# A change to a kernel

A Trainium2 kernel in raw Bass. Each change is traced through the code before it is run; then its result is given, and at the end why.

## The inputs

From the reference program:

~~~python
D_MODEL = 1024
BATCH = 1
SEQ = 512
DEPTH = 2
GRID_W = 64
CTX_LEN = 256
HEAD_DIM = 64
GROUP_W = D_MODEL // 4
N_HEADS = GROUP_W // HEAD_DIM
N_KV_HEADS = N_HEADS // 2
GQ = N_HEADS // N_KV_HEADS
KV_W = N_KV_HEADS * HEAD_DIM
IN_W = 5 * GROUP_W + 2 * (GROUP_W + 2 * KV_W)
SHORT_CONV = 3
CONF_CONV = 31
WINDOW = 128
Q_BLOCK = 128
N_EXPERTS = 16
EXPERT_FF = D_MODEL
CAPACITY_FACTOR = 2
ROPE_THETA = 10000.0
EPS = 1e-6
DEPTH_2 = 1
GDN_HEADS = 4
GDN_HEAD_DIM = 128
GDN_WIDTH = GDN_HEADS * GDN_HEAD_DIM
CONV_WIDTH = 4
CHUNK = 64
SWA_HEADS = 8
SWA_HEAD_DIM = 64
SWA_WIDTH = SWA_HEADS * SWA_HEAD_DIM
DILATED_CONFIGS = ((128, 1), (512, 4), (2048, 16))
BAND_BLOCK = 128
MIX_WIDTH = GDN_WIDTH + SWA_WIDTH
IN_SIZES = (3 * GDN_WIDTH, GDN_WIDTH, GDN_HEADS, GDN_HEADS, SWA_WIDTH, SWA_WIDTH, SWA_WIDTH)
IN_COLS = sum(IN_SIZES)
IN_SPLITS = tuple(int(c) for c in np.cumsum(IN_SIZES)[:-1])
D_FF = 2816
FFN_CONV_WIDTH = 3
RMS_EPS = 1e-6
L2_EPS = 1e-6
def setup_inputs(seed=0):
    out = dict(first_inputs(seed))
    for name, value in second_inputs(seed + 1).items():
        if name != "x":
            out[name + "_2"] = value
    return out
def setup_inputs(seed=0):
    import zlib
    import numpy as np
    out = dict(_drawn_inputs(seed))
    spreads = {}
    factors = {'ada_b': 2.932,
     'norm1_g': 6.313,
     'norm2_g': 6.537,
     'conv_b_b': 64.0,
     'conv_ln_g': 200.0,
     'conv_ln_b': 200.0,
     'sink': 8.0,
     'q_norm_g': 57.565,
     'k_norm_g': 179.969,
     'final_g': 4.461,
     'ln1_2': 3.564,
     'gdn_norm_2': 6.349,
     'ln2_2': 11.122,
     'ln_f_2': 21.485}
    for name, (base, spread) in spreads.items():
        noise = np.random.default_rng([zlib.crc32(name.encode()), seed]).standard_normal(out[name].shape)
        drawn = base * np.exp(spread * noise) if base else spread * noise
        out[name] = __import__('jax').numpy.asarray(drawn.astype(out[name].dtype))
    for name, factor in factors.items():
        out[name] = (out[name] * factor).astype(out[name].dtype)
    return out
~~~

## The kernel

This version passes the check below. Parts that the changes do not touch are left out, as marked.

~~~python
import numpy as np
import concourse.bass as bass
from concourse import mybir
from contextlib import ExitStack
F32 = mybir.dt.float32
F32R = mybir.dt.float32r
U32 = mybir.dt.uint32
ALU = mybir.AluOpType
ACT = mybir.ActivationFunctionType
AX = mybir.AxisListType
D = 1024
NRING = 3
# ... lines 13 to 21 left out
V_LN1, V_LN2, V_CQ, V_FC = V_L + 2 * V_LN, V_L + 2 * V_LN + 8, V_L + 2 * V_LN + 16, V_L + 2 * V_LN + 64
NVEC = V_FC + 66
R_GDN, R_SINK, R_QK = 0, 128, 136
# ... lines 25 to 30 stand in the diff
        self.sem, self.n, self.at, self.sure = sem, 0, {}, False
    def __call__(self, *names):
        self.n += 1
        for name in names:
            name = name if isinstance(name, tuple) else (name,)
            assert self.at.get(name, self.n) == self.n, name
            self.at[name] = self.n
        return 1
    def __getitem__(self, name):
        name = name if isinstance(name, tuple) else (name,)
        return self.at[name] if self.sure else self.at.get(name, 1)
# ... lines 42 to 49 left out
class Ring:
    def __init__(self, slots, freed):
        self.slots, self.freed, self.i = slots, freed, -1
    def take(self, *free):
        self.i += 1
        k, before = self.slots[self.i % len(self.slots)], {}
# ... lines 56 to 59 left out
        return k, [(done.sem, n) for done, n in before.items()]
# ... lines 61 to 69 left out
def weight_steps():
    loads, steps, laid = [], [], {}
    def add(name, lead, row, nk, col, w, mode):
        if mode == "f":
            halves = [(0, 8, c, min(256, w - c)) for c in range(0, w, 256)]
        else:
            halves = [(k, min(4, nk - k), 0, w) for k in range(0, nk, 4)]
        for k0, nj, c0, cw in halves:
            ld = dict(name=name, lead=lead, row=row + 128 * k0, col=col + c0, nj=nj, cw=cw, at=laid.get(name, 0),
                      steps=[], slots=(0, 1, 2))
            laid[name] = ld["at"] + 128 * nj * cw
            loads.append(ld)
            if mode == "raw":
                parts = [(None, k0, nj, 0)]
            elif mode == "f":
                parts = [((slice(0, 8), slice(c, min(c + 128, cw))), 0, 8, c0 + c) for c in range(0, cw, 128)]
            else:
                parts = [((slice(j, j + 2), slice(0, cw)), k0 + j, 2, 0) for j in range(0, nj, 2)]
            for part, kk, n, cc in parts:
                st = dict(i=len(steps), load=len(loads) - 1, raw=mode == "raw", part=part, k0=kk, n=n, c0=cc)
                ld["steps"].append(st)
                steps.append(st)
# ... lines 92 to 95 left out
    for l in range(2):
        first, start = len(loads), len(steps)
        for c0, cw in ((768, 512), (0, 512), (512, 256)):
# ... lines 99 to 118 left out
        if l == 1:
            for ld in loads[first + 1:wide]:
                ld["slots"] = (0, 1, 2, 3)
        for ld in loads[wide:]:
            ld["slots"] = (7, 8, 9, 4, 5, 6, 10, 0, 1, 2, 3) if l else (4, 5, 6, 8, 3, 12, 13, 9, 11, 1, 2, 0)
        for ld in loads[wide - (4 if l else 3):]:
            ld["expert"] = True
        if l == 0:
            last = len(loads)
            ada(1, LATE)
            for ld in loads[last:]:
# ... lines 130 to 136 stand in the diff
    add("w_in2", (), 0, 8, 1536, 512, "k")
    third, mix = len(loads), len(steps)
    for half in (0, 512):
        for k0 in (512, 0) if half == 0 else (0, 512):
            add("w_out2", (), k0, 4, half, 512, "k")
    for r0, r1 in FFN:
        for c0 in range(r0, r1, 512):
            for wt in ("w_gate2", "w_up2"):
                add(wt, (), 0, 8, c0, min(512, r1 - c0), "f")
        for half in (0, 512):
            add("w_down2", (), r0, (r1 - r0) // 128, half, 512, "k")
    for ld in loads[third:]:
        ld["slots"] = (0, 1, 2, 3)
    for st in steps[mix:mix + LOOK + 1]:
# ... lines 151 to 154 left out
    for ld in loads:
# ... lines 156 to 159 left out
        ld.update(slot=k, n=count[k], before=last.get(k), after=split if k in (4, 5, 6, 10) else None)
# ... lines 161 to 165 left out
        for st in ld["steps"]:
# ... lines 167 to 173 left out
    next(ld for ld in loads if ld["slot"] == NRING)["rows"] = True
    next(ld for ld in loads if ld["slot"] == NRING and ld["lead"][0])["sums"] = True
    next(ld for ld in loads[third:] if ld["slot"] == NRING)["scratch"] = True
# ... lines 177 to 198 left out
def attention_plan(l, need_ctx):
    T = 6
    items = [(m, t, h) for m in range(2) for t in range(T if need_ctx else 4) for h in (0, 2, 1, 3)]
    parts = [0, 1] if need_ctx else [0]
    units = [(0, u) for u in range(4, 12)] + [(1, u) for u in EARLY] if need_ctx else []
    plan, keys, now = [], [], [0]
# ... lines 205 to 316 left out
def experts_plan(need_ctx):
    T = 6 if need_ctx else 4
    plan, late, work = [], [], []
# ... lines 320 to 431 left out
def second_plan():
    plan = []
    later = [("col", n, c) for n in ("qb", "kb") for c in range(4)] + [("tok", n, k) for n in ("vb", "z") for k in (0, 2, 4, 6)]
    units = (4, 5, 6, 7, 0, 1, 2, 3)
    for k, piece in enumerate(later):
        if 0 < k <= 8:
            plan.append(("sum", k - 1, units[k - 1]))
        if k < 8:
            plan.append(("square", k, units[k], units[k - 2]))
        plan.append(piece)
# ... lines 442 to 448 stand in the diff
            plan += [("turn", k - 5, 4), ("values", k - 5)]
        if k == 9:
            plan.append(("eg",))
# ... lines 452 to 483 left out
            plan.append(chunks.pop(0))
    assert not chunks
# ... lines 486 to 492 stand in the diff
        def sem(name):
            return es.enter_context(nc.semaphore(name))
# ... lines 495 to 497 left out
        RT_W = sb("ROUTER", 128, 2, 8, 32)
        X = sb("X", 128, 6, D)
        RING = sb("RING", 128, NRING, 2048)
        with nc.sbuf_tensor("WHL", [128, 2, NQ, 1024], F32R) as WHL:
            WH, WL = WHL[:, 0, :, :], WHL[:, 1, :, :]
# ... lines 503 to 506 left out
        SM = sb("SM", 128, 512)
# ... lines 508 to 513 left out
        with nc.sbuf_tensor("AS", [128, 15360], F32R) as AS:
# ... lines 515 to 529 left out
        rows_in, mask_in, bias_in = sem("rows_in"), sem("mask_in"), [sem(f"bias_in{i}") for i in range(2)]
        weights_in = [sem(f"weights_in{i}") for i in range(NRING + 11)]
        P, A, V, G = Done(pe), Done(act), Done(dve), Done(pool)
        N_CONSTS = 16 * 3
        def ar(off, *dims):
            return shaped(AR, off, dims)
        def rf(off, *dims):
            return shaped(RF, off, dims)
        def asp(off, *dims):
            return shaped(AS, off, dims)
# ... lines 540 to 546 stand in the diff
            return weights_at[ld["name"]][ld["at"]:ld["at"] + 128 * n].rearrange("(p n) -> p n", n=n)
        def landing(ld):
            if ld["slot"] < NRING:
# ... lines 550 to 554 left out
            else:
                b = (rf(8192, 2048), rf(10240, 2048), ar(4096, 2048), rf(6144, 2048), ar(2048, 2048),
# ... lines 557 to 560 left out
        def halves(st):
            nj, cw = st["n"], st["part"][1].stop - st["part"][1].start
            h, lo = WH[:, st["q"], 0:nj * cw], WL[:, st["q"], 0:nj * cw]
            return h.rearrange("p (j n) -> p j n", j=nj), lo.rearrange("p (j n) -> p j n", j=nj)
        where = {}
        def held(*key):
            k = where.get(key, (0,))
            return PS[:, 512 * k[0]:512 * k[-1] + 512]
# ... lines 569 to 628 left out
        GX, GC = ar(0, 1024), ar(1024, 1024)[0:64, :]
# ... lines 630 to 632 left out
        CD, CE = [rf(8704, 512), rf(9216, 512)], [rf(9728, 512), ar(10688, 512)]
        HTH2, HTL2 = rr(0, 8, 512), rr(4096, 8, 512)
        XG, HN2, JUNK = ar(0, 4, 1024), ar(4096, 4, 1024), [ar(8192 + 1024 * t, 1024) for t in range(4)]
        KTOK, VTOK = ar(0, 4, 4, 128), ar(2048, 4, 4, 128)
        C = ar(4096, 12, 512)
# ... lines 638 to 646 stand in the diff
        BIAS = [ar(14336, 512), ar(14848, 512)]
        UU, TT_, AT, AQ = rf(0, 4, 512), rf(2048, 4, 512), rf(4096, 4, 512), rf(6144, 4, 512)
        WS = [XS[:, 512 * i:512 * i + 512] for i in range(4)]
        CMS = [CON[:, C_ROPE:C_ROPE + 512], TM0, TM1, ROW[:, R_QK:R_QK + 512]]
        AZ, RESET = TM0[0:4, :], TM1[0:4, :]
        SQ = [CMS[0], CMS[3]]
        BC, GCC, EG, KDC = (SM[:, 16 * i:16 * i + 16] for i in (8, 9, 10, 11))
        DL = SM[:, 192:208].rearrange("p (h t) -> p h t", t=4)
        RW, NWT = ar(8192, 4, 4, 128), ar(6144, 4, 512)
# ... lines 656 to 670 left out
        def sync(e):
# ... lines 672 to 675 left out
            for ld in loads:
                if "consts" in ld:
                    e.dma_start(CON[:, C_MP:NCONST], consts[:, C_MP:NCONST]).then_inc(consts_in, 16)
                    e.dma_start(ROW[:, :], rows.to_broadcast([128, NROW])).then_inc(consts_in, 16)
                    e.dma_start(SM[0:4, 500:502], heads).then_inc(consts_in, 16)
                if "router" in ld:
                    for l in range(2):
                        e.dma_start(RT_W[:, l, :, :], router[l].rearrange("(j p) e -> p j e", p=128)).then_inc(router_in, 16)
# ... lines 684 to 699 left out
                if ld["before"] is not None:
                    for st in ld["before"]["steps"]:
                        if st["raw"]:
                            e.wait_ge(pe, P["w", st["i"]])
                        elif st["pool"]:
                            e.wait_ge(pool, G["lo", st["i"]])
                        else:
                            e.wait_ge(dve, V["lo", st["i"]])
# ... lines 708 to 723 left out
        def tensor(e):
            todo, freed = iter(steps), {}
            every = Ring([(i,) for i in range(8)], freed)
            def bank(ring, key, *free):
                k, before = ring.take(*free)
                for s, n in before:
                    e.wait_ge(s, n)
                where[key] = k
                return held(*key)
            def weights():
# ... lines 734 to 738 left out
                if st["pool"]:
                    e.wait_ge(pool, G["lo", st["i"]])
                else:
                    e.wait_ge(dve, V["lo", st["i"]])
# ... lines 743 to 780 left out
            def project(l, need_ctx):
# ... lines 782 to 785 left out
                for f, s, t0, n in order:
                    if f not in got:
                        got[f] = weights()
                    st, h, lo = got[f]
# ... lines 790 to 808 left out
                for m in range(2):
                    for t in range(6):
                        where["pm", l, m, t] = None
                    for _ in range(4):
                        st, h, lo = weights()
# ... lines 814 to 840 left out
            def turn_keys(ring, l, m, t, need_ctx):
# ... lines 842 to 844 left out
                if m:
                    e.wait_ge(pool, G["rt", l, m, t])
# ... lines 847 to 857 left out
            def attend(l, need_ctx):
# ... lines 859 to 864 left out
                for what, *k in plans[l][0]:
# ... lines 866 to 920 left out
                    elif what == "values":
# ... lines 922 to 924 left out
                        at = [blocks_of(l, i - 1 + r, m, t) for r in range(2)]
# ... lines 926 to 946 left out
            def route(l, need_ctx):
                T = 6 if need_ctx else 4
# ... lines 949 to 1094 left out
            def columns(names, fresh=None, ring=every):
                for c, name in enumerate(names):
                    st, h, lo = weights()
# ... lines 1098 to 1154 left out
            def between():
                flow, rule = Ring([(i,) for i in range(4)], freed), Ring([(i,) for i in range(4, 8)], freed)
                mix_steps = {}
                for what, *k in plan2:
# ... lines 1159 to 1184 left out
                    elif what == "scalars":
                        o = bank(rule, ("scalars",), (V, ("scalars",)))
                        e.wait_ge(dve, V["g",])
                        turned(o, 4, [BR[:, z] for z in tiles4], ("br",))
                        turned(o[:, 16:32], 4, [GR[:, z] for z in tiles4], ("scalars",))
# ... lines 1190 to 1196 stand in the diff
                        for z in tiles4:
# ... lines 1198 to 1204 stand in the diff
                        for z in tiles4:
                            ins = e.matmul(o[:, z], C[:, 4 + h, z], C[:, h, z], start=True, stop=True)
                        ins.then_inc(pe, P(("kq", h)))
# ... lines 1208 to 1212 left out
                    elif what == "cm":
                        n, h = k
                        o = bank(rule, ("cm", n, h), (A, ("ws", n, h)))
                        e.wait_ge(pool, G["cm", n, h])
# ... lines 1217 to 1235 left out
                    elif what == "nw":
# ... lines 1237 to 1239 left out
                        e.wait_ge(pool, G["rw", 3])
# ... lines 1241 to 1257 left out
                    elif what == "out":
                        t, = k
                        z, vn = tiles4[t], VNS[t % 2]
                        if t < 3:
                            o = bank(rule, ("ds", t), (V, ("state", t)))
                            e.wait_ge(act, A["vnew", t])
                            e.wait_ge(pool, G["kdec", t])
# ... lines 1265 to 1291 left out
            for l in range(2):
# ... lines 1293 to 1300 left out
                if need_ctx:
                    for n, u in enumerate(LATE):
                        for q in range(2):
                            ada(every, 1, u, q)
                        if n:
                            ada(every, 1, LATE[n - 1], 3)
                    ada(every, 1, LATE[-1], 3)
# ... lines 1308 to 1320 stand in the diff
                for n in range(4 * (1 - half), 8 - 4 * half, 2):
                    turn = 4 * (1 - half)
                    tokens(every, ("mix2", half), V, 8, n, lambda j: YH2[(j + turn) % 8], lambda j: YL2[(j + turn) % 8])
            tokens(every, ("mix2", 1), V, 8, 4, lambda j: YH2[j], lambda j: YL2[j], 4, 2)
# ... lines 1325 to 1338 left out
        def scalar(e):
            todo = iter(ahead)
            def weights():
                for st in next(todo):
# ... lines 1343 to 1354 left out
                    e.activation(h, load_buffer(ld)[:, js, cs], ACT.Copy).then_inc(act, A(("hi", st["i"])))
            def ada(l, u, q):
                if q < 2:
                    weights()
                elif q == 2:
# ... lines 1360 to 1362 left out
                    e.activation(ROW4, held("ada", l, u), ACT.Copy).then_inc(act, A(("adarow", l, u)))
            def preload(fn, c):
                e.activation(SM[0:1, c:c + 1], CON[0:1, C_ONE:C_ONE + 1], fn)
            def square(dst, key, t, src, c):
                e.activation(dst, src[:, t, :], ACT.Square, accum_out=SM[:, c + t:c + t + 1]).then_inc(act, A(("ss", key, t)))
            def root(key, t, c):
                e.wait_ge(dve, V["ms", key, t])
                e.activation(SM[:, c + t:c + t + 1], SM[:, c + t:c + t + 1], ACT.Sqrt).then_inc(act, A(("rms", key, t)))
# ... lines 1371 to 1438 left out
            def roots(l, need_ctx):
# ... lines 1440 to 1443 left out
                e.activation(SM[:, 16:52], SM[:, 16:52], ACT.Sqrt).then_inc(act, A(("drms", l)))
# ... lines 1445 to 1458 left out
            def attend(l, need_ctx):
# ... lines 1460 to 1464 left out
                for what, *k in plans[l][0]:
# ... lines 1466 to 1481 left out
                    elif what == "halve":
                        z = slice(0, 768 if need_ctx else 512)
                        e.wait_ge(dve, V["gated", l, 1 if need_ctx else 0, 1])
                        for j in range(2):
                            e.activation(YHI[j][:, z], YT[:, j, z], ACT.Copy).then_inc(act, A(("yhi", l, j)))
# ... lines 1487 to 1505 left out
                    elif what == "flip":
# ... lines 1507 to 1512 left out
                        e.activation(ETB[i % 4][:, 0:n1], held("eT", l, i)[:, 0:n1], ACT.Copy).then_inc(act, A(("eT", l, i)))
# ... lines 1514 to 1526 left out
                    elif what == "values":
# ... lines 1528 to 1531 left out
                        e.activation(SHARE[i // 2 % 2], held("pv", l, i)[:, 128:256], ACT.Copy).then_inc(act, A(("pv", l, i)))
                A.at["attended", l] = A.n
            def mix_out(l):
                z = slice(0, 512 if l else 768)
                e.wait_ge(dve, V["attended", l])
                for j in range(2, 8):
                    src = YT[:, j, z] if j < 4 else YT2[:, j - 4, z]
                    e.activation(YHI[j][:, z], src, ACT.Copy).then_inc(act, A(("yhi", l, j)))
# ... lines 1540 to 1545 left out
            def route(l, need_ctx):
                T = 6 if need_ctx else 4
# ... lines 1548 to 1555 left out
                e.activation(PARTS[:, 0:512], held("parts", l, 0), ACT.Copy).then_inc(act, A(("parts", l, 0)))
# ... lines 1557 to 1560 left out
            def experts(l, need_ctx):
                T, n_ = (6, 96) if need_ctx else (4, 64)
                for what, *k in plans[l][1]:
# ... lines 1564 to 1583 left out
                    elif what == "low2":
# ... lines 1585 to 1587 left out
                        e.activation(CU[n % 2][0:32, :], CT[n % 2][32:64, :], ACT.Copy).then_inc(act, A(("low2", l, n)))
# ... lines 1589 to 1604 left out
                    elif what == "result":
# ... lines 1606 to 1616 left out
                        elif stage == 1:
                            e.wait_ge(dve, V["downB", l, ex, half])
                            e.activation(CE[i % 2][0:32, :], CD[i % 2][32:64, :], ACT.Copy).then_inc(act, A(("dn2", l, i)))
# ... lines 1620 to 1633 left out
                    elif what == "route":
# ... lines 1635 to 1639 left out
                        e.activation(st[:, 0:512], held("route", l, g, 0), ACT.Copy).then_inc(act, A(("route", l, g, 0)))
# ... lines 1641 to 1661 left out
            def attend2(i):
# ... lines 1663 to 1684 left out
                if 0 <= i - 4 < n_items:
                    h, qt = heads2[i - 4]
                    if h % 2 and qt == 3:
                        e.wait_ge(pe, P["ybT", h // 2])
                        e.activation(YBT[:, h // 2, :], held("ybT", h // 2), ACT.Copy).then_inc(act, A(("ybT", h // 2)))
            def between():
                for what, *k in plan2:
                    if what == "col":
# ... lines 1693 to 1695 left out
                        e.activation((QB if name == "qb" else KB)[:, c, :], held(name, c), ACT.Copy).then_inc(act, A((name, c)))
                    elif what == "tok":
                        name, n = k
                        weights()
                        for t in range(4 if n == 6 else 0):
                            e.wait_ge(pe, P[name, t])
                            if name == "vb":
                                e.activation(VB[:, t, :], held(name, t), ACT.Copy).then_inc(act, A((name, t)))
# ... lines 1704 to 1716 left out
                    elif what == "turn":
                        t, f0 = k
                        e.wait_ge(pe, P["tok", t, f0])
# ... lines 1720 to 1725 stand in the diff
                    elif what == "decay":
                        h, = k
                        e.wait_ge(dve, V["dec", h])
                        e.activation(WS[h], WS[h], ACT.Exp).then_inc(act, A(("dec", h)))
                        e.wait_ge(pe, P["gb", h])
                        e.activation(CMS[h], held("gb", h), ACT.Exp).then_inc(act, A(("egb", h)))
                    elif what == "kdc":
                        e.activation(KDC, KDC, ACT.Exp).then_inc(act, A(("kdc",)))
                    elif what == "first":
                        h, = k
                        e.wait_ge(pe, P["u0T", h])
                        e.activation(TT_[:, h, :], held("u0T", h), ACT.Copy).then_inc(act, A(("u0T", h)))
                    elif what == "cm":
# ... lines 1739 to 1742 left out
                        e.activation(WS[h], held("cm", n, h), ACT.Copy).then_inc(act, A(("ws", n, h)))
                    elif what == "nw":
                        h, = k
                        e.wait_ge(pe, P["nw", h])
                        e.activation(NWT[:, h, :], held("nw", h), ACT.Copy, scale=-1.0).then_inc(act, A(("nw", h)))
                    elif what == "vnew":
# ... lines 1749 to 1752 left out
                        e.activation(VNS[t % 2], held("vnew", t), ACT.Copy).then_inc(act, A(("vnew", t)))
# ... lines 1754 to 1769 left out
                    elif what == "y2":
# ... lines 1771 to 1776 left out
                        e.activation(YH2[j], YAT[:, j, :] if j < 4 else YBT[:, j - 4, :], ACT.Copy).then_inc(act, A(("y2", j)))
# ... lines 1778 to 1792 left out
            for l in range(2):
                need_ctx = l == 0
                T = 6 if need_ctx else 4
# ... lines 1796 to 1808 left out
                if l:
                    e.wait_ge(pe, P["logits", 1])
                    e.dma_start(FG, frow[0:1, :].to_broadcast([128, D])).then_inc(rows_in, 16)
# ... lines 1812 to 1817 left out
            for half, c in enumerate((28, 0)):
                z = slice(512 * half, 512 * half + 512)
                for t in range(4):
                    e.wait_ge(dve, V["sent", 1, 7, t, half])
                    e.activation(HN2[:, t, z], X[:, t, z], ACT.Square, accum_out=SM[:, c + t:c + t + 1]
# ... lines 1823 to 1825 left out
            for t in range(4):
                e.wait_ge(pool, G["xg", t])
                square(JUNK[t], "2b", t, XG, 16)
                if t:
                    root("2b", t - 1, 20)
                else:
# ... lines 1832 to 1844 stand in the diff
            e.activation(AZ, AZ, ACT.Exp, scale=-1.0).then_inc(act, A(("gexp",)))
            e.wait_ge(dve, V["gone"])
            e.activation(AZ, AZ, ACT.Ln).then_inc(act, A(("gln",)))
            e.activation(SM[0:4, 502:503], SM[0:4, 500:501], ACT.Exp).then_inc(act, A(("alog",)))
# ... lines 1849 to 1854 left out
            e.dma_start(VECY, frow[1:2, :].to_broadcast([128, D])).then_inc(rows_in, 16)
# ... lines 1856 to 1858 left out
            for part, r0, pairs in ffn_plan():
# ... lines 1860 to 1864 left out
                for n, (f, fl) in enumerate(pairs):
# ... lines 1866 to 1869 left out
                    e.activation(GH[:, fl, :], GS[(slot + n) % 6], ACT.Copy).then_inc(act, A(("gh", f)))
# ... lines 1871 to 1877 left out
        def vector(e):
            todo = iter(ahead)
            def weights():
                for st in next(todo):
                    if st["raw"] or st["pool"]:
                        continue
                    h, lo = halves(st)
                    js, cs = st["part"]
                    e.wait_ge(act, A["hi", st["i"]])
                    e.tensor_tensor(lo, load_buffer(loads[st["load"]])[:, js, cs], h.bitcast(F32), ALU.subtract
                                    ).then_inc(dve, V(("lo", st["i"])))
# ... lines 1889 to 1906 left out
            def mean_square(key, t, c=0):
                e.wait_ge(act, A["ss", key, t])
                e.tensor_scalar(SM[:, 6 + t:7 + t], SM[:, t:t + 1], 1.0 / D, EPS, ALU.mult, ALU.add).then_inc(dve, V(("ms", key, t)))
# ... lines 1910 to 1939 left out
            def project(l, need_ctx):
# ... lines 1941 to 1944 left out
                def convolve_some():
                    for s, tap in pieces[:each]:
# ... lines 1947 to 1955 left out
                        else:
                            j, i = tap
                            d, w = j - 15, vb + V_CB + 2 * j + i
                            lo, hi = max(0, -d), min(n, n - d)
# ... lines 1960 to 2018 left out
            def mean_heads(l, need_ctx):
# ... lines 2020 to 2022 left out
                e.tensor_scalar(SM[:, 16:52], SM[:, 16:52], 1.0 / 64, EPS, ALU.mult, ALU.add).then_inc(dve, V(("dms", l)))
# ... lines 2024 to 2079 left out
            def attend(l, need_ctx):
# ... lines 2081 to 2084 left out
                for what, *k in plans[l][0]:
# ... lines 2086 to 2091 left out
                    elif what == "inverse":
                        e.wait_ge(act, A["drms", l])
                        e.reciprocal(SM[:, 16:52], SM[:, 16:52]).then_inc(dve, V(("rinv", l)))
# ... lines 2095 to 2196 left out
            def route(l, need_ctx):
                T = 6 if need_ctx else 4
# ... lines 2199 to 2218 left out
                e.tensor_tensor(a3, l3, mxb, ALU.subtract).then_inc(dve, V(("centred", l)))
# ... lines 2220 to 2243 left out
                for s, t0, n in streams(l)[:2 if need_ctx else 1]:
                    e.wait_ge(pe, P["posT", l, s])
                    e.tensor_copy(ar(6240 + 16 * t0, 16 * n), held("posT", l, s)[:, 0:16 * n]).then_inc(dve, V(("pos", l, s)))
# ... lines 2247 to 2389 left out
            def split2(hi, lo, name, vcol):
                for j in range(8):
                    e.wait_ge(act, A[name, j])
                    e.scalar_tensor_tensor(lo[:, j, :], held(name, j), VEC[:, vcol + j:vcol + j + 1],
                                           hi[:, j, :].bitcast(F32), ALU.mult, ALU.subtract).then_inc(dve, V((name, j)))
# ... lines 2395 to 2422 left out
            def between():
                idb = IDN.unsqueeze(1).to_broadcast([128, 4, 128])
                m0 = CON[:, C_LEV:C_LEV + 128].unsqueeze(1).to_broadcast([128, 4, 128])
                for what, *k in plan2:
# ... lines 2427 to 2440 left out
                    elif what == "unit":
                        i, f = k
                        wk = WS[i % 2]
                        e.wait_ge(act, A["norm2", f])
                        e.reciprocal(wk, wk).then_inc(dve, V())
# ... lines 2446 to 2451 stand in the diff
                    elif what == "decay":
                        h, = k
                        gb = held("gb", h)
                        e.wait_ge(pe, P["gb", h])
                        e.wait_ge(dve, V.n)
                        for t, z in enumerate(tiles4):
                            gc = GCC[:, 4 * t + h:4 * t + h + 1]
                            e.tensor_scalar(WS[h][:, z], gb[:, z], gc, 0.0, ALU.subtract, ALU.min).then_inc(dve, V())
                            names = [("dec", h)] if t == 3 else []
                            e.tensor_tensor(KDC[:, 4 * t + h:4 * t + h + 1], gb[:, 128 * t + 127:128 * t + 128], gc, ALU.subtract
                                            ).then_inc(dve, V(*names))
                    elif what == "head":
# ... lines 2464 to 2466 left out
                        e.wait_ge(pool, G["causal", h])
                        e.tensor_tensor(AT[:, h, :], held("kk", h), WS[h], ALU.mult).then_inc(dve, V(("kkd", h)))
                        e.wait_ge(dve, V.n)
                        e.wait_ge(pe, P["bb", h])
                        e.tensor_tensor(AT[:, h, :], held("bb", h), AT[:, h, :], ALU.mult).then_inc(dve, V(("at", h)))
# ... lines 2472 to 2547 left out
            for l in range(2):
                need_ctx = l == 0
                T = 6 if need_ctx else 4
# ... lines 2551 to 2566 left out
            def norm_scale(t):
# ... lines 2568 to 2571 left out
                e.tensor_scalar(rr_, r2, SM[:, 6 + t:7 + t], None, ALU.mult).then_inc(dve, V())
# ... lines 2573 to 2580 left out
            for t in range(4):
# ... lines 2582 to 2584 left out
                else:
                    e.wait_ge(act, A["rms", "2a", 3])
                    e.reciprocal(SM[:, 6:10], SM[:, 6:10]).then_inc(dve, V())
                e.wait_ge(act, A["ss", "2b", t])
                e.wait_ge(dve, V.n)
                e.tensor_scalar(r2, SM[:, 16 + t:17 + t], r, r, ALU.mult, ALU.mult).then_inc(dve, V())
                e.wait_ge(dve, V.n)
                e.tensor_scalar(r2, r2, 1.0 / D, EPS, ALU.mult, ALU.add).then_inc(dve, V(("ms", "2b", t)))
# ... lines 2593 to 2595 left out
            split2(HTH2, HTL2, "xT", V_LN1)
            for t in range(4):
                e.wait_ge(dve, V["hn", "2b", t])
                e.tensor_scalar(X[:, t, :], XG[:, t, :], SM[:, 6 + t:7 + t], None, ALU.mult).then_inc(dve, V())
            for f in range(12):
                weights()
# ... lines 2602 to 2609 stand in the diff
            e.wait_ge(dve, V.n)
            e.scalar_tensor_tensor(GR, GR, 0.0, AZ, ALU.max, ALU.add).then_inc(dve, V())
            e.tensor_scalar(SM[0:4, 502:503], SM[0:4, 502:503], -1.0, None, ALU.mult).then_inc(dve, V())
            e.wait_ge(dve, V.n)
            e.tensor_scalar(GR, GR, SM[0:4, 502:503], None, ALU.mult).then_inc(dve, V())
            e.wait_ge(mask_in, 32)
            e.wait_ge(dve, V.n)
            e.tensor_tensor_scan(GR, RESET, GR, 0.0, ALU.mult, ALU.add).then_inc(dve, V(("g",)))
# ... lines 2618 to 2622 left out
            for part, r0, pairs in ffn_plan():
# ... lines 2624 to 2629 left out
                for n, (f, fl) in enumerate(pairs):
# ... lines 2631 to 2636 left out
                    e.tensor_tensor(GL[:, fl, :], g_, GH[:, fl, :].bitcast(F32), ALU.subtract).then_inc(dve, V(("gl", f)))
# ... lines 2638 to 2642 left out
        def gpsimd(e):
            todo = iter(ahead)
            def weights(n=1):
                for _ in range(n):
                    for st in next(todo):
                        if st["raw"] or not st["pool"]:
                            continue
                        h, lo = halves(st)
                        js, cs = st["part"]
                        e.wait_ge(act, A["hi", st["i"]])
                        e.tensor_tensor(lo, load_buffer(loads[st["load"]])[:, js, cs], h.bitcast(F32), ALU.subtract
                                        ).then_inc(pool, G(("lo", st["i"])))
            def turn(l, t, need_ctx):
# ... lines 2656 to 2662 left out
                e.tensor_tensor(sv, sv, SSD[:, t, h0:6].unsqueeze(2).to_broadcast([128, 6 - h0, 64]), ALU.mult
                                ).then_inc(pool, G())
                e.wait_ge(pool, G.n)
                e.tensor_tensor(src, src, ROW[:, R_QK + 384 * l + 64 * h0:R_QK + 384 * l + 384], ALU.mult
                                ).then_inc(pool, G())
                e.wait_ge(pool, G.n)
                if t < 4:
                    co = C_ROPE + 128 * t
                    cos = CON[:, co:co + 64].unsqueeze(1).to_broadcast([128, 6, 64])
                    e.tensor_tensor(T1.rearrange("p (h d) -> p h d", d=64), sv, cos, ALU.mult).then_inc(pool, G())
# ... lines 2673 to 2675 left out
                    for b_ in range(2):
                        for a_ in range(2):
                            sn = n5[:, a_, b_, :].unsqueeze(1).to_broadcast([128, 6, 16])
                            e.tensor_tensor(o5[:, :, a_, b_, :], s5[:, :, a_, 1 - b_, :], sn, ALU.mult).then_inc(pool, G())
                e.wait_ge(pool, G.n)
                if t < 4:
# ... lines 2682 to 2684 left out
                    e.tensor_tensor(qo, q1, q2, ALU.add).then_inc(pool, G())
                    e.tensor_tensor(rt[:, 256:384], T1[:, 256:384], T2[:, 256:384], ALU.add
                                    ).then_inc(pool, G(("rt", l, 1, t)))
                    return
                if h0 == 0:
                    q1 = src[:, 0:256].rearrange("p (k g d) -> p k g d", k=2, g=2)
                    qo = rt[:, 0:256].rearrange("p (g k d) -> p k g d", k=2, g=2)
                    e.tensor_copy(qo, q1).then_inc(pool, G())
                e.tensor_copy(rt[:, 256:384], QKV[:, t, 768:896]).then_inc(pool, G(("rt", l, 1, t)))
            weights(8)
            for l in range(2):
# ... lines 2696 to 2703 left out
                for half in range(2):
                    weights(4)
                    for t in range(0, nt, 1 + half):
                        z = slice(512 * half, 512 * half + 512)
                        e.wait_ge(dve, V["mix", l, half, t])
                        e.tensor_tensor(X[:, t, z], X[:, t, z], TMPB[(half * nt + t) % 4], ALU.add
                                        ).then_inc(pool, G(("x", l, half, t)))
# ... lines 2711 to 2737 left out
            for half in range(2):
                z = slice(512 * half, 512 * half + 512)
                for t in range(4):
# ... lines 2741 to 2746 stand in the diff
                return v.rearrange("p (t h) -> p t h", h=4)[:, t, :].unsqueeze(2).to_broadcast([128, 4, 128])
            for what, *k in plan2:
                if what in ("col", "tok", "early"):
                    weights()
                elif what == "values":
# ... lines 2752 to 2754 left out
                    e.tensor_tensor(VTOK[:, t, :, :], VTOK[:, t, :, :], by_token(BC, t), ALU.mult).then_inc(pool, G())
                elif what == "keys":
                    t, = k
                    e.wait_ge(act, A["tok", t, 4])
                    e.tensor_tensor(RW[:, t, :, :], KTOK[:, t, :, :], by_token(BC, t), ALU.mult).then_inc(pool, G())
                    e.wait_ge(pool, G.n)
                    e.wait_ge(act, A["eg",])
                    e.tensor_tensor(RW[:, t, :, :], RW[:, t, :, :], by_token(EG, t), ALU.mult).then_inc(pool, G(("rw", t)))
                elif what == "kdec":
                    t, = k
                    e.wait_ge(act, A["kdc",])
                    e.tensor_tensor(KTOK[:, t, :, :], KTOK[:, t, :, :], by_token(KDC, t), ALU.mult).then_inc(pool, G(("kdec", t)))
                elif what == "causal":
# ... lines 2768 to 2770 left out
                    e.tensor_tensor(d3, d3, cau, ALU.mult).then_inc(pool, G(("causal", h)))
                elif what == "mask":
# ... lines 2773 to 2778 left out
                    e.tensor_tensor(CMS[h].rearrange("p (t i) -> p t i", i=128),
                                    AT[:, h, :].rearrange("p (t i) -> p t i", i=128), mk, ALU.mult
                                    ).then_inc(pool, G(("cm", n, h)))
# ... lines 2782 to 2802 left out
def tables():
# ... lines 2804 to 2817 left out
    ang = np.concatenate([a_r, a_r, a_c, a_c], -1).astype(f)
    cos, sin = np.cos(ang).astype(f), np.sin(ang).astype(f)
    sgn = np.concatenate([-np.ones(16), np.ones(16)] * 2).astype(f)
# ... lines 2821 to 2823 left out
    for s in range(7):
        b = 1 << s
        m = (q // (2 * b) == k // (2 * b)) & ((k // b) % 2 == 1) & ((q // b) % 2 == 0)
# ... lines 2827 to 2835 stand in the diff
        dist = 128 * (3 - b) + q - k
        cnt = np.zeros((128, 128))
        for window, dil in ((128, 1), (512, 4), (2048, 16)):
            cnt += (dist >= 0) & (dist % dil == 0) & (dist <= window)
        for h in range(8):
            s = 2.0 ** -(h + 1.0)
            bias[h, :, 128 * b:128 * b + 128] = np.where(cnt > 0, 8.0 * (np.log(np.maximum(cnt, 1)) - s * dist), NEG)
    return con, hc, bias
def as_loaded(weights):
    out = {name: np.empty(a.size, np.float32) for name, a in weights.items()}
    for ld in weight_steps()[0]:
        nj, cw, name = ld["nj"], ld["cw"], ld["name"]
        block = weights[name][ld["lead"]][ld["row"]:ld["row"] + 128 * nj, ld["col"]:ld["col"] + cw]
        out[name][ld["at"]:ld["at"] + 128 * nj * cw] = block.reshape(nj, 128, cw).transpose(1, 0, 2).reshape(-1)
    return out
def kernel(**inputs):
    import concourse.bacc as _bacc
    from concourse.bass_utils import run_bass_kernel_spmd as _run
    g = {n: np.asarray(a) for n, a in inputs.items()}
    def col(a):
        return np.reshape(a, (-1, 128)).T
# ... lines 2857 to 2861 left out
    rows = [g["gdn_norm_2"][0], g["sink"][0], g["sink"][1]]
    for l in range(2):
        rows += [g["q_norm_g"][l]] * 4 + [g["k_norm_g"][l]] * 2
# ... lines 2865 to 2874 stand in the diff
        "vecs": np.concatenate(cols, 1), "rows": np.concatenate(rows)[None, :],
        "frow": np.stack([g["final_g"], g["ln_f_2"]]),
        "heads": np.stack([g["a_log_2"][0], g["dt_bias_2"][0]], 1),
        "consts": con, "hconst": hc, "bias": bias,
# ... lines 2879 to 2885 stand in the diff
    feeds, args = {}, []
    for n, a in arrays.items():
        a = np.ascontiguousarray(a)
        feeds[f"in_{n}_dram"] = a
        args.append(nc.dram_tensor(f"in_{n}_dram", a.shape, mybir.dt.from_np(a.dtype), kind="ExternalInput").ap())
    args.append(nc.dram_tensor("out_0_dram", (512, D), F32, kind="ExternalOutput").ap())
    program(nc, *args)
    r = _run(nc, [feeds], core_ids=[0])
    return r.results[0]["out_0_dram"].reshape(1, 512, D)
~~~

## The check

Each version is built for the chip and then run in the instruction-level simulator with its race detector on. The run must end, and the outputs must be finite and agree with the reference within bounds. A version can fail by a data race, a semaphore race, a deadlock, NaN or inf, wrong values, a read of memory that it has not written, or a refusal by the build. The simulator fills memory that was never written with NaN and refuses most reads of bytes that still belong to an earlier tile.

## Change 1, to the kernel above

~~~diff
--- before.py
+++ after.py
@@ -25,6 +25,7 @@
 NROW = R_QK + 768
 C_ID, C_ONE, C_MP, C_MN, C_IOTA, C_ROPE, C_LEV, C_CAU = 0, 128, 256, 384, 512, 576, 1088, 1984
 C_TOK = 2112
+BG_W = 36
 NCONST = C_TOK + 6
 class Done:
     def __init__(self, sem):
@@ -130,7 +131,7 @@
                 ld["slots"] = (1, 2, 8, 4, 5, 6)
     for c0 in (0, 512, 1024):
         add("w_in2", (), 0, 8, c0, 512, "f")
-    add("w_in2", (), 0, 8, 2048, 8, "f")
+    add("w_bg2", (), 0, 8, 0, BG_W, "f")
     for c0 in (2056, 2568):
         add("w_in2", (), 0, 8, c0, 512, "f")
     add("w_in2", (), 0, 8, 3080, 512, "k")
@@ -442,7 +443,7 @@
         if 0 < k <= 8:
             plan.append(("unit", k - 1, units[k - 1]))
         if k == 3:
-            plan.append(("scalars",))
+            plan += [("scalars",), ("rowhalves",)]
         if 1 <= k <= 4:
             plan.append(("turn", k - 1, 8))
         if 5 <= k <= 8:
@@ -486,7 +487,7 @@
     plan += [("y2", 4), ("y2", 5), ("y2", 6), ("y2", 7), ("out", 3), ("early",), ("flip", 2), ("mix", 0, 0), ("gate", 3), ("mix", 0, 1), ("mix", 0, 2), ("flip", 3), ("mix", 0, 3)]
     return plan + [("mix", 2, t) for t in range(4)] + [("y2", j) for j in range(4)]
 def program(nc, vecs, rows, frow, heads, consts, hconst, bias, x, ctxt, ada_w, w_in, w_out, router,
-            w_gate, w_up, w_down, w_in2, w_out2, w_gate2, w_up2, w_down2, out):
+            w_gate, w_up, w_down, w_in2, w_bg2, w_out2, w_gate2, w_up2, w_down2, out):
     with ExitStack() as es:
         def sb(name, *shape):
             return es.enter_context(nc.sbuf_tensor(name, list(shape), F32))
@@ -540,7 +541,7 @@
         def rr(off, *dims):
             return shaped(RR, off, dims)
         loads, steps, ahead = weight_steps()
-        weights_at = dict(ada_w=ada_w, w_in=w_in, w_out=w_out, w_gate=w_gate, w_up=w_up, w_down=w_down, w_in2=w_in2,
+        weights_at = dict(ada_w=ada_w, w_in=w_in, w_out=w_out, w_gate=w_gate, w_up=w_up, w_down=w_down, w_in2=w_in2, w_bg2=w_bg2,
                           w_out2=w_out2, w_gate2=w_gate2, w_up2=w_up2, w_down2=w_down2)
         def in_dram(ld):
             n = ld["nj"] * ld["cw"]
@@ -638,9 +639,10 @@
         Z = ar(10240, 4, 512)
         VB = ar(12288, 4, 512)
         QB, KB = rf(8192, 4, 512), rf(10240, 4, 512)
-        HSEL = RT_W[0:4, :, :, :].rearrange("p a b c -> p (a b c)")
+        HSEL = RT_W[0:36, :, :, :].rearrange("p a b c -> p (a b c)")
         FG = VECY
         BR, GR = VECY[0:4, 0:512], VECY[0:4, 512:1024]
+        GSP, BSP, HSP = (asp(o, 512)[0:36, :] for o in (10240, 10752, 11264))
         WF, XS = WIDE[:, :, :].rearrange("p a b -> p (a b)"), X[:, 4:6, :].rearrange("p a b -> p (a b)")
         EB2, ET2, SB2 = ([WF[:, 1024 * i + 512 * k:1024 * i + 512 * k + 512] for k in range(2)] for i in range(3))
         YH, YBT = shaped(WF, 3072, (4, 128)), shaped(WF, 3584, (4, 512))
@@ -1190,7 +1192,8 @@
                     elif what == "decay":
                         h, = k
                         o = bank(rule, ("gb", h), (A, ("egb", h)))
-                        e.matmul(o, HSEL[:, 128 * h:128 * h + 128], GR, start=True, stop=True).then_inc(pe, P(("gb", h)))
+                        e.wait_ge(dve, V["gsp",])
+                        e.matmul(o, HSP[:, 128 * h:128 * h + 128], GSP, start=True, stop=True).then_inc(pe, P(("gb", h)))
                     elif what == "head":
                         h, = k
                         o = bank(rule, ("kk", h), (V, ("kkd", h)))
@@ -1198,7 +1201,8 @@
                             ins = e.matmul(o[:, z], C[:, 4 + h, z], C[:, 4 + h, z], start=True, stop=True)
                         ins.then_inc(pe, P(("kk", h)))
                         o = bank(rule, ("bb", h), (V, ("at", h)))
-                        e.matmul(o, HSEL[:, 128 * h:128 * h + 128], BR, start=True, stop=True).then_inc(pe, P(("bb", h)))
+                        e.wait_ge(dve, V["bsp",])
+                        e.matmul(o, HSP[:, 128 * h:128 * h + 128], BSP, start=True, stop=True).then_inc(pe, P(("bb", h)))
                     elif what == "query":
                         h, = k
                         o = bank(rule, ("kq", h), (V, ("aq", h)))
@@ -1308,13 +1312,11 @@
             turn_tiles(HN2, "2b", lambda j: ("xT", j), lambda j: (V, ("xT", j)))
             columns([(V, ("qkvc", f)) for f in range(12)], "xT")
             st, h, lo = weights()
-            for i in range(2):
-                o = bank(every, ("bg", i), (A, ("beta",)) if i == 0 else (V, ("graw",)))
-                for j in range(8):
-                    for n, (w, x_) in enumerate(((h, HTH2), (h, HTL2), (lo, HTH2))):
-                        ins = e.matmul(o[0:4, :], w[:, j, 4 * i:4 * i + 4], x_[:, j, :], start=j == n == 0,
-                                       stop=j == 7 and n == 2)
-                ins.then_inc(pe, P(*([("w", st["i"]), ("bg", 1)] if i else [("bg", 0)])))
+            o = bank(every, ("bg",), (A, ("beta",)), (V, ("graw",)))
+            for j in range(8):
+                for n, (w, x_) in enumerate(((h, HTH2), (h, HTL2), (lo, HTH2))):
+                    ins = e.matmul(o[0:BG_W, :], w[:, j, :], x_[:, j, :], start=j == n == 0, stop=j == 7 and n == 2)
+            ins.then_inc(pe, P(("w", st["i"]), ("bg",)))
             between()
             e.wait_ge(dve, V["y2", 3])
             for half in range(2):
@@ -1720,6 +1722,13 @@
                         e.activation((KTOK if f0 == 4 else VTOK)[:, t, :, :],
                                      held("tok", t, f0).rearrange("p (a b) -> p a b", b=128), ACT.Copy
                                      ).then_inc(act, A(("tok", t, f0)))
+                    elif what == "rowhalves":
+                        e.wait_ge(mask_in, 32)
+                        e.wait_ge(pool, G["spare",])
+                        e.activation(HSP, HSEL, ACT.Copy).then_inc(act, A(("hsp",)))
+                        e.activation(BSP[0:4, :], BR, ACT.Copy).then_inc(act, A(("bhi",)))
+                        e.wait_ge(dve, V["g",])
+                        e.activation(GSP[0:4, :], GR, ACT.Copy).then_inc(act, A(("ghi",)))
                     elif what == "eg":
                         e.wait_ge(dve, V["scalars"])
                         e.activation(EG, GCC, ACT.Exp).then_inc(act, A(("eg",)))
@@ -1832,13 +1841,13 @@
                     root("2a", 3, 6)
             root("2b", 3, 20)
             e.dma_start(HSEL, hconst[:, 0:512]).then_inc(mask_in, 16)
-            e.dma_start(RESET, hconst[:, 512:1024]).then_inc(mask_in, 16)
+            e.dma_start(RESET, hconst[0:4, 512:1024]).then_inc(mask_in, 16)
             split2(HTH2, "xT", V_LN1)
             preload(ACT.Silu, 504)
             columns([("qkvc", f) for f in range(12)], silu_conv)
             weights()
-            e.wait_ge(pe, P["bg", 0])
-            e.activation(BR, held("bg", 0)[0:4, :], ACT.Sigmoid).then_inc(act, A(("beta",)))
+            e.wait_ge(pe, P["bg",])
+            e.activation(BR, held("bg")[0:4, :], ACT.Sigmoid).then_inc(act, A(("beta",)))
             e.wait_ge(dve, V["graw"])
             e.activation(AZ, GR, ACT.Abs).then_inc(act, A(("gabs",)))
             e.wait_ge(act, A.n)
@@ -2446,6 +2455,11 @@
                         e.wait_ge(dve, V.n)
                         e.scalar_tensor_tensor(C[:, f, :], wk, 128 ** -0.5 if f < 4 else 1.0, C[:, f, :], ALU.mult, ALU.mult
                                                ).then_inc(dve, V(("unit", f)))
+                    elif what == "rowhalves":
+                        e.wait_ge(act, A["bhi",])
+                        e.tensor_tensor(BSP[32:36, :], BR, BSP[0:4, :].bitcast(F32), ALU.subtract).then_inc(dve, V(("bsp",)))
+                        e.wait_ge(act, A["ghi",])
+                        e.tensor_tensor(GSP[32:36, :], GR, GSP[0:4, :].bitcast(F32), ALU.subtract).then_inc(dve, V(("gsp",)))
                     elif what == "scalars":
                         e.wait_ge(pe, P["scalars"])
                         e.tensor_copy(SM[:, 128:160], held("scalars")[:, 0:32]).then_inc(dve, V(("scalars",)))
@@ -2602,8 +2616,8 @@
                 e.wait_ge(pe, P["qkvc", f])
                 convolve(C[:, f, :], ("qkvc", f), 4, lambda j: VEC[:, V_CQ + 12 * j + f:V_CQ + 12 * j + f + 1])
             weights()
-            e.wait_ge(pe, P["bg", 1])
-            e.tensor_scalar(GR, held("bg", 1)[0:4, :], SM[0:4, 501:502], None, ALU.add).then_inc(dve, V(("graw",)))
+            e.wait_ge(pe, P["bg",])
+            e.tensor_scalar(GR, held("bg")[32:36, :], SM[0:4, 501:502], None, ALU.add).then_inc(dve, V(("graw",)))
             e.wait_ge(act, A["gexp",])
             e.tensor_scalar(AZ, AZ, 1.0, None, ALU.add).then_inc(dve, V(("gone",)))
             e.wait_ge(act, A["alog",])
@@ -2741,6 +2755,7 @@
                     e.wait_ge(dve, V["sent", 1, 7, t, half])
                     e.tensor_tensor(XG[:, t, z], X[:, t, z], FG[:, z], ALU.mult).then_inc(pool, G(*[("xg", t)] * half))
             e.wait_ge(dve, V["hn", "2b", 3])
+            e.memset(ar(10240, 1024)[0:36, :], 0.0).then_inc(pool, G(("spare",)))
             weights(2 + 12 + 1)
             cau = CON[:, C_CAU:C_CAU + 128].unsqueeze(1).to_broadcast([128, 4, 128])
             def by_token(v, t):
@@ -2827,9 +2842,9 @@
         con[:, C_LEV + 128 * s:C_LEV + 128 * s + 128] = m
     con[:, C_CAU:C_CAU + 128] = k >= q
     con[:, C_TOK:C_TOK + 6] = i[:, None] + 128 * np.arange(6)
-    hc = np.zeros((4, 1024), f)
+    hc = np.zeros((36, 1024), f)
     for h in range(4):
-        hc[h, 128 * h:128 * h + 128] = 1.0
+        hc[h, 128 * h:128 * h + 128] = hc[32 + h, 128 * h:128 * h + 128] = 1.0
     hc[:, 512:1024] = (np.arange(512) % 128 != 0)
     bias = np.zeros((8, 128, 512), f)
     for b in range(4):
@@ -2865,10 +2880,12 @@
     by_half = [np.arange(64) + 64 * h for h in (0, 2, 1, 3)]
     by_half = np.concatenate([np.arange(512)] + [512 + 256 * m + hr for m in range(2) for hr in by_half])
     con, hc, bias = tables()
+    bg = np.zeros((D, BG_W), np.float32)
+    bg[:, 0:4], bg[:, 32:36] = g["w_in_2"][0][:, 2048:2052], g["w_in_2"][0][:, 2052:2056]
     laid = as_loaded({
         "ada_w": g["ada_w"], "w_in": g["w_in"], "w_out": g["w_out"][:, by_half, :],
         "w_gate": g["w_gate"], "w_up": g["w_up"], "w_down": g["w_down"],
-        "w_in2": g["w_in_2"][0], "w_out2": g["w_out_2"][0], "w_gate2": g["w_gate_2"][0],
+        "w_in2": g["w_in_2"][0], "w_bg2": bg, "w_out2": g["w_out_2"][0], "w_gate2": g["w_gate_2"][0],
         "w_up2": g["w_up_2"][0], "w_down2": g["w_down_2"][0],
     })
     arrays = {
@@ -2879,7 +2896,7 @@
         "x": g["x"][0], "ctxt": g["ctx"][0], "ada_w": laid["ada_w"], "w_in": laid["w_in"], "w_out": laid["w_out"],
         "router": np.pad(g["router_w"], ((0, 0), (0, 0), (0, 16))),
         "w_gate": laid["w_gate"], "w_up": laid["w_up"], "w_down": laid["w_down"],
-        "w_in2": laid["w_in2"], "w_out2": laid["w_out2"], "w_gate2": laid["w_gate2"], "w_up2": laid["w_up2"],
+        "w_in2": laid["w_in2"], "w_bg2": laid["w_bg2"], "w_out2": laid["w_out2"], "w_gate2": laid["w_gate2"], "w_up2": laid["w_up2"],
         "w_down2": laid["w_down2"],
     }
     nc = _bacc.Bacc("TRN2", target_bir_lowering=False, num_devices=1)
~~~

### Trace

1. The hunks in order.
- `BG_W = 36`; the 8-wide load of `w_in2` becomes a 36-wide load of the new `w_bg2`, mode "f".
- Plan item `("rowhalves",)` follows `("scalars",)` at k == 3.
- `HSEL` grows to 36 partitions of `RT_W`; `GSP, BSP, HSP = asp(10240/10752/11264, 512)[0:36, :]`.
- PE "decay" and "head": operands become `HSP`, `GSP`, `BSP`, behind waits on `V["gsp"]`, `V["bsp"]`.
- PE projection: banks `("bg",0)`, `("bg",1)` merge into one bank `("bg",)`, output `o[0:36, :]`.
- ACT "rowhalves": three copies, `A["hsp"]`, `A["bhi"]`, `A["ghi"]`.
- `RESET` loads `hconst[0:4, ...]`; ACT reads `held("bg")[0:4]`.
- DVE "rowhalves": two subtractions into partitions 32:36.
- DVE reads `held("bg")[32:36]`.
- Pool: `memset(ar(10240, 1024)[0:36, :], 0.0)`, `G["spare"]`.
- Host: `hc` has 36 rows, `bg` is [1024, 36].

2. The load. `halves = [(0, 8, 0, 36)]`, and `parts` has one entry, `slice(0, 36)`. It is one load and one step as before, so `weights(2 + 12 + 1)` and the slot counts stay. A partition holds 8 × 36 = 288 elements, within 2048 of a landing slot and 1024 of `WH[:, q]`. `as_loaded` lays 128 × 288 = 36864 = 1024 × 36 elements, which fills `laid["w_bg2"]` exactly. `w_bg2` follows `w_in2` both in `arrays` and in `program`.

3. The projection. The stationary operand `w[:, j, :]` is [128, 36], the moving one [128, 512], the output 36 × 512 fp32, one bank. Trips run j=0,n=0 (start) to j=7,n=2 (stop), 24 matmuls in one group. Rows 0:4 get columns 2048:2052 and rows 32:36 get 2052:2056, the old i=0 and i=1. The values match.

4. Readers of the merged bank. Before the change ACT read bank `("bg",0)` and DVE read bank `("bg",1)`. Now:
- ACT: `e.wait_ge(pe, P["bg",])`, then `activation(BR, held("bg")[0:4, :], ACT.Sigmoid)`.
- DVE: `e.wait_ge(pe, P["bg",])`, then `tensor_scalar(GR, held("bg")[32:36, :], ...)`.

Is either read ordered behind the other? Both wait for the same value of `pe`. ACT's `wait_ge(dve, V["graw"])` stands after the sigmoid, and DVE's `wait_ge(act, A["gexp",])` stands after its read. DVE's `weights()` before its read waits only on `A["hi", i]`, issued ahead of the sigmoid. The removed loop carried no wait between the two; separate banks made one unnecessary. So two engines read one bank with nothing between them, ACT in quadrant 0 and DVE in quadrant 1. The Trainium skill, page "PSUM — Partial Sum Buffer", states that read against read by ScalarE and VectorE collides within one bank and quadrant, that different quadrants of one bank ran clean when measured, and gives guarding by whole bank as the simple rule. The 32-row offset satisfies the finer rule. Whether the race detector tracks by bank or by quadrant the Trainium skill does not say. The unordered pair in one bank is certain on every run, since one increment releases both.

5. Operand partitions of that DVE read. The tensor input is PSUM from partition 32, the pointer scalar `SM[0:4, 501:502]` is SBUF from 0, the output `GR` is SBUF from 0. The Trainium skill, page "VectorE: DVE Perf Modes", names the start-partition refusal for SBUF inputs of `tensor_tensor` and its kin; `tensor_scalar` is not in that list and has one SBUF input here. If engine channels are numbered from the start of an access, channel c should pair partition 32+c with scalar row c. A builder check on this mix remains a small open risk.

6. DVE "rowhalves". `BR` and `BSP[0:4]` both start at partition 0, as do `GR` and `GSP[0:4]`, so the two-input rule holds. The output starts at 32, a quadrant start, in F32R through `asp`, the form of `tensor_tensor(lo, ..., h.bitcast(F32), subtract)`. Each read of a high half waits on `A["bhi"]` or `A["ghi"]`. DVE's read of `GR` follows the scan: ACT waited `V["g"]` before `ghi`, and DVE waits on `ghi`.

7. Who writes all 36 rows? `HSP`: the ACT copy writes 0:36 from `HSEL`, loaded whole by DMA, behind `wait_ge(mask_in, 32)`. Both DMAs still add 16, total 32. `GSP` and `BSP`: rows 0:4 by ACT, 32:36 by DVE, rows 4:32 only by the memset, which names `ar(10240, 1024)`, not `asp`. Columns 10240:11264 cover exactly `GSP` and `BSP` if `AR` is the fp32 view of `AS`. The definition of `AR` is left out. `AS` has 15360 columns and `BIAS` ends at `ar(14848, 512)` = 15360, which fits one buffer. `hc` rows 4:32 are zero in columns 0:512, so finite rows there add nothing. The matmul sums hi and lo over 36 rows: row h plus row 32+h.

8. Order before PE. `gsp` follows `ghi`, which ACT issues after `hsp` and after `wait_ge(pool, G["spare"])`. The PSUM page of step 4 gives ScalarE a strict FIFO queue; PE's read of `HSP` has no wait of its own on `A["hsp"]`, and rests on the counter `act` having passed that value by `ghi`, which holds since `A["hsp"] < A["bhi"] < A["ghi"]`. `BR` is read by ACT's copy after ACT's own sigmoid; later ACT waits lie between, partly in lines left out.

9. Aliasing. `Z = ar(10240, 4, 512)` spans 10240:12288, over `GSP`, `BSP`, `HSP` (10240:11776). `later` holds 8 "col" pieces (k 0..7), "vb" (k 8..11), "z" (k 12..15); ACT evacuates only when n == 6, so `Z` is written at k = 15, after `wait_ge(pe, P["z", t])`. If "decay" and "head" precede that piece on PE, that wait covers their reads; if they follow it, `Z` overwrites the new operands. Their place in the plan is left out (lines 452 to 483), as is the write of `Z`.

10. The memset. `JUNK[2]` is `ar(10240, 1024)`, written by `square(JUNK[2], "2b", 2, ...)`. Pool first waits `V["hn","2b",3]`; DVE reached that after `wait_ge(act, A["ss","2b",t])` for t = 0..3, so the junk write is complete. `JUNK[3]` at 11264 under `HSP` is covered the same way through `G["spare"]`. No cycle arises: ACT's wait on `V["g"]` and Pool's memset need nothing issued after "rowhalves".

11. Weighing. Loads, indices, semaphore counts and the junk overlap close. The first new unordered pair is that of step 4: ACT and DVE released together by `P["bg"]` onto one PSUM bank, on every run. It is a fault only if conflicts are tracked by bank rather than quadrant, which is not settled. Behind it rank the open overlap with `Z` (a race or wrong values) and a build refusal in step 5. These are slightly more likely together than a clean run, and the forecast is a data race as a PSUM bank conflict on `held("bg")`.

Verdict before the run: it fails with a data race (chance of passing: 42 in 100).

### Result

The version read memory that it had not written, or went out of bounds.

~~~text
RuntimeError: Attempt to read data for sbuf tensor AS (id: 21) accessed memory that's potentially conflicting with
  - AR (line 493, 
~~~

## Trying a fix

The message, which is cut, says that a read through `AS` met bytes that belong to `AR`; its line 493 is the `nc.sbuf_tensor` call in `sb`, where `AR` is allocated. `BSP` and `GSP` are `asp` views. Their rows 0:4 come from ACT and rows 32:36 from DVE, both through `asp`. Rows 4:32, columns 10240:11264, come only from the change's `e.memset(ar(10240, 1024)[0:36, :], 0.0)`, so these bytes belong to `AR` when a PE matmul reads all 36 rows. Likely that matmul is in "decay" or "head". `HSP` is written whole through `asp`. The repair must write the zeros through `asp` before `G["spare"]`. Pool is the place, since ACT already waits for that name. A write of `Z` ahead of the matmuls would give the same message, but its order rests on left-out lines.

~~~diff
--- before.py
+++ after.py
@@ -2756,5 +2756,8 @@
                     e.tensor_tensor(XG[:, t, z], X[:, t, z], FG[:, z], ALU.mult).then_inc(pool, G(*[("xg", t)] * half))
             e.wait_ge(dve, V["hn", "2b", 3])
-            e.memset(ar(10240, 1024)[0:36, :], 0.0).then_inc(pool, G(("spare",)))
+            spare = ar(10240, 1024)[0:36, :]
+            e.memset(spare, 0.0).then_inc(pool, G())
+            e.wait_ge(pool, G.n)
+            e.tensor_tensor(asp(10240, 1024)[0:36, :], spare, spare, ALU.subtract).then_inc(pool, G(("spare",)))
             weights(2 + 12 + 1)
             cau = CON[:, C_CAU:C_CAU + 128].unsqueeze(1).to_broadcast([128, 4, 128])
~~~

The subtraction reads zeros through `AR` and writes zeros over the same bytes through `AS`, in the F32R output form that Pool's `lo` already uses. `G["spare"]` now marks that write, and the extra count moves all later names together. ACT and DVE then replace rows 0:4 and 32:36. The main risk is `Z` over the same columns, if its evacuation comes before the last "head"; the shared PSUM bank of `("bg",)` also remains. Chance of passing: 57 in 100.

The patched version passed the check.

The run bears out that the refused bytes were the zeros under rows 4:32, which only `ar` had written, and that the likely overlap with `Z`, a guess at left-out lines, draws no objection. It does not show which matmul was refused. The patch was not run on a chip. It only quiets the check: the same zeros land on the same bytes. It keeps the whole change and gives up one more Pool instruction and a wait. In `as_loaded`, the last 8 × 1024 = 8192 elements of `w_in2` stay unfilled, though no load reads them.

## Why change 1 failed

The rule is the simulator's, as the message shows: most reads under one tensor's name are refused while the bytes were last written under the name of an overlapping tensor. Before the change the lines were safe from it, since the "decay" and "head" matmuls read `HSEL`, `GR` and `BR` where they now read `HSP`, `GSP` and `BSP`, and none of the three old operands is taken through `asp`.

If `ar` and `asp` share offsets (definition left out), `G["spare"]` already ordered the zeros before the reads, and only the checker objects; not run on a chip.

The trace in hindsight. Step 7 reached the line and let it go: rows 4:32 are written "only by the memset, which names `ar(10240, 1024)`, not `asp`", covering them "if `AR` is the fp32 view of `AS`". The step took a matching size as a sign of one buffer, and step 11 dropped the point from the ranking. The printed `shaped(AR, ...)` and `shaped(AS, ...)`, with `AS` allocated by its own `nc.sbuf_tensor("AS", ...)`, and the stated refusal of bytes belonging to an earlier tile pointed to this fault, which depends on no schedule. With the definition of `AR` left out it was a risk to rank first, not a certainty.

Step 11 instead ranked first the two reads of `held("bg")`, although step 4 had found them in different quadrants, which the Trainium skill, page "PSUM — Partial Sum Buffer", reports as measured clean. The patched version keeps those reads, the operand mix of step 5 and the placement over `Z` of step 9, and neither the simulator nor the build objects to them. It also keeps the ordering of step 8, which the race detector accepts.

To carry over. Where two tensor names cover the same SBUF bytes and a new operand is read under one of them, list the last writer of every partition and column it reads, padding rows included, and check that each writer uses that name; a fill through the other name leaves most such reads refused by the simulator.
